# A change to a kernel

A Trainium2 kernel in raw Bass for eight cores. Each change is traced through the code before it is run; then its result is given, and at the end why.

## The inputs

From the reference program:

~~~python
D_MODEL = 1024
BATCH = 8
SEQ = 2048
DEPTH = 4
DEC_BATCH = 128
DEC_SEQ = 8
PAST_LEN = 16384
PAGE_SIZE = 128
POOL_WINDOWS = (2, 4, 8, 16)
N_POOL_GROUPS = len(POOL_WINDOWS)
POOL_GROUP_DIM = D_MODEL // 8
WIDTH_A = N_POOL_GROUPS * POOL_GROUP_DIM
POOL_BUF = max(POOL_WINDOWS) - 1
CHUNK = 128
N_SGU_HEADS = 8
SGU_HEAD_DIM = D_MODEL // N_SGU_HEADS
WIDTH_B = N_SGU_HEADS * SGU_HEAD_DIM
D_FF = 4 * D_MODEL
D_IN = WIDTH_A + 2 * WIDTH_B + 2 * D_MODEL
EPS = 1e-6
kernel_name = "pool_sgu_gated_hybrid_step"
def setup_inputs(seed: int = 0) -> dict:
    key = jax.random.key(seed)
    ks = jax.random.split(key, 24)
    f32 = jnp.float32
    def nrm(k, shape, scale):
        return jax.random.normal(k, shape, f32) * scale
    return {
        "x_prompt": nrm(ks[0], (BATCH, SEQ, D_MODEL), 1.0),
        "x_sample": nrm(ks[1], (DEC_BATCH, DEC_SEQ, D_MODEL), 1.0),
        "state_pool": nrm(ks[2], (DEPTH, DEC_BATCH, POOL_BUF, WIDTH_A), 1.0),
        "w_in": nrm(ks[3], (DEPTH, D_MODEL, D_IN), D_MODEL ** -0.5),
        "w_pool_grp": nrm(ks[4], (DEPTH, N_POOL_GROUPS, POOL_GROUP_DIM, POOL_GROUP_DIM), POOL_GROUP_DIM ** -0.5),
        "pool_scale": 1.0 + nrm(ks[5], (DEPTH, WIDTH_A), 0.1),
        "w_spatial": nrm(ks[6], (DEPTH, N_SGU_HEADS, CHUNK, CHUNK), 0.1),
        "b_spatial": 1.0 + nrm(ks[7], (DEPTH, N_SGU_HEADS, CHUNK), 0.1),
        "ln_v_g": 1.0 + nrm(ks[8], (DEPTH, WIDTH_B), 0.05),
        "ln_v_b": nrm(ks[9], (DEPTH, WIDTH_B), 0.02),
        "w_branch_a": nrm(ks[10], (DEPTH, WIDTH_A, D_MODEL), WIDTH_A ** -0.5),
        "w_branch_b": nrm(ks[11], (DEPTH, WIDTH_B, D_MODEL), WIDTH_B ** -0.5),
        "w_out": nrm(ks[12], (DEPTH, D_MODEL, D_MODEL), D_MODEL ** -0.5),
        "w_up": nrm(ks[13], (DEPTH, D_MODEL, D_FF), D_MODEL ** -0.5),
        "w_down": nrm(ks[14], (DEPTH, D_FF, D_MODEL), D_FF ** -0.5),
        "g_pre_mix": 1.0 + nrm(ks[15], (DEPTH, D_MODEL), 0.05),
        "g_post_mix": 1.0 + nrm(ks[16], (DEPTH, D_MODEL), 0.05),
        "g_pre_ffn": 1.0 + nrm(ks[17], (DEPTH, D_MODEL), 0.05),
        "g_post_ffn": 1.0 + nrm(ks[18], (DEPTH, D_MODEL), 0.05),
    }
~~~

## The kernel

This version passes the check below. Parts that the changes do not touch are left out, as marked.

~~~python
import numpy as np
from contextlib import ExitStack
import concourse.bass as bass
import concourse.mybir as mybir
from concourse.bass_utils import run_bass_kernel_spmd
F32 = mybir.dt.float32
BF16 = mybir.dt.bfloat16
AF = mybir.ActivationFunctionType
ALU = mybir.AluOpType
D = 1024
DEPTH = 4
NCORES = 8
SEQ = 2048
EPS = 1e-6
TMAX = 768
# ... lines 16 to 22 stand in the diff
ENGINES = ("pe", "act", "dve", "pool", "sp")
SL_A, SL_U, SL_V, SL_BA, SL_GA, SL_GB, SL_WO, SL_UP, SL_DN = 0, 1, 3, 5, 6, 8, 12, 14, 22
SL_US = 30
B11, B21, B12, B22 = 0, 2, 4, 6
# ... lines 27 to 33 stand in the diff
class Layer:
    def __init__(self, L):
        self.L, self.bi, self.l = L, L // DEPTH, L % DEPTH
        p0, npr, samp = BLOCKS[self.bi]
        self.npr, self.samp = npr, samp
        self.T = npr + (128 if samp else 0)
        self.NT = self.T // 128
        self.NP = self.NT // 2
        self.H = 128 * self.NP
        self.SBASE = 15 + npr
        self.first, self.last = L == 0, self.l == DEPTH - 1
# ... lines 45 to 51 stand in the diff
        self.mt = [list(range(self.M)), list(range(self.M, self.NT))]
        self.ffn = [(0, self.H), (self.H, self.T - self.H)]
        self.ft = [list(range(self.NP)), list(range(self.NP, self.NT))]
        used = [self.xs(i) for i in range(self.NT)] + ([self.xs(self.NT), SPK] if samp else [])
        self.free = [k for k in range(NX) if k not in used]
    def xs(self, i):
        return (6 * self.bi + i) % NX
    def late(self, i):
        return self.l == 0 and self.bi > 0 and i > 2
    def is_s(self, i):
        return self.samp and i == self.NT - 1
    def half(self, i):
# ... lines 64 to 77 stand in the diff
    return 0.17 + N / 1200.0
def dve_us(N, rate=1):
    return 0.15 + N / 960.0 / rate
SUMMED = {"C22": ["B12-B22"], "Y": ["B21-B11"], "X": ["B11+B22"], "C12": ["B12+B11"], "C21": ["B21+B22"]}
class Plan:
    def __init__(self):
        self.order = {e: [] for e in ENGINES}
        self.clk = {e: 0.0 for e in ENGINES}
# ... lines 86 to 88 left out
        self.free_at = {}
        self.there = {}
# ... lines 91 to 95 left out
    def put(self, e, us, ready, *step):
        end = max(self.clk[e], ready) + us
        self.clk[e] = end - (0.08 if e == "dve" else 0.0)
        self.order[e].append(step)
        self.when[step] = end + (0.26 if e == "pe" else 0.1)
        return self.when[step]
    def dma(self, e, us, lat, *step):
        self.clk[e] += 0.55 if e == "pool" else 0.05
        self.tdma = max(self.clk[e], self.tdma) + us
        self.order[e].append(step)
        return self.tdma + lat
# ... lines 107 to 128 left out
        while self.chains:
            self.advance(min(self.chains, key=lambda c: c[0]))
# ... lines 131 to 142 stand in the diff
        for s in slabs:
            while (L, s) not in self.there:
                self.load_next()
# ... lines 146 to 153 left out
        return [("htc", L, nk, i) for i in tiles]
# ... lines 155 to 206 left out
    def begin(self):
# ... lines 208 to 214 left out
        def first():
# ... lines 216 to 232 left out
        for what in ("cols", "invcnt", "bmask"):
# ... lines 234 to 248 left out
        for half in halves:
# ... lines 250 to 260 left out
        for half in halves:
# ... lines 262 to 275 left out
        for kind, c0, w in segs:
# ... lines 277 to 328 left out
    def up_group(self, y, j, n):
        N = y.ffn[n][1]
        self.need(y.L, SL_UP + j // 4)
        r = self.mm(mm_us(8, N), "up", y.L, j, n, after=self.normed("f", y.L, y.ft[n]))
        r = self.evac(r, N, "up", y.L, j, n)
# ... lines 334 to 344 stand in the diff
        after = {1: self.normed("f", L, y.ft[0]), 2: [("seedb", L, i)], 3: [("seede", L, i), ("tsum", L, 4)],
                 4: [("j22", L, i), ("tsum", L, 4)], 5: [("tsum", L, 1)], 6: [("seedb", L, i), ("tsum", L, 2)],
                 7: [("seede", L, i), ("tsum", L, 3)]}[k]
# ... lines 348 to 356 left out
    def st_relu(self, y, i):
        self.put("act", 0.19 + 2 * y.H * 0.000845, 0.0, "ur", y.L, i)
    def st_squares(self, y, s):
# ... lines 360 to 366 stand in the diff
        for jj in range(3):
            self.up_group(y, jj, 0)
# ... lines 369 to 372 left out
        for i, k in ((3, 1), (1, 2), (2, 2), (3, 2)):
            self.st(y, i, k)
# ... lines 375 to 380 stand in the diff
                self.need_norm("f", L, y.ft[1])
                for jj in range(3):
                    self.up_group(y, jj, 1)
# ... lines 384 to 407 left out
            if 3 < i < NQ - 1:
                self.st(y, i + 1, 1)
# ... lines 410 to 415 stand in the diff
                self.up_tile(y, s)
# ... lines 417 to 431 stand in the diff
        L = 0 if y is None else y.nxt
        if phase == 0:
            self.put("dve", dve_us(1024, 2), 0.0, "wmt", L)
# ... lines 435 to 440 left out
    def layer(self, y):
        L = y.L
# ... lines 443 to 504 left out
        for j in range(8):
# ... lines 506 to 529 left out
            if y.samp and j == 4:
                self.dma("sp", 1.5, 2.0, "svs", L)
# ... lines 532 to 537 stand in the diff
                self.branch_b(y, j, 1)
        for i in range(y.M, y.NT):
# ... lines 540 to 545 left out
    def up_plain(self, y):
        L = y.L
        self.need_norm("f", L, y.ft[0])
# ... lines 549 to 556 stand in the diff
            for jj in range(4):
                self.up_group(y, s8 * 4 + jj, 1)
            if y.nxt is not None:
# ... lines 560 to 567 stand in the diff
        if y.nxt is not None:
            self.dma("sp", 1.5, 2.0, "g", y.nxt, "pre_m")
        for s8 in range(4, 8):
# ... lines 571 to 578 stand in the diff
        for q in halves:
            self.need(y.L, SL_DN + o + q, SL_DN + a + q, SL_DN + b + q)
            self.put("dve", 2.28, 0.0, "wsum", y.L, what, o + q)
    def prod(self, y, name, p, w, parts=range(4)):
        for part in parts:
# ... lines 584 to 587 left out
            after = [{"C22": ("zcopy", y.L, p), "C11": ("yz", y.L, p), "C12": ("xc", y.L, p),
                      "C21": ("wseed", y.L, p)}.get(name)]
            after += [("wsum", y.L, summed, w + q) for summed in SUMMED.get(name, ())]
# ... lines 591 to 598 stand in the diff
            self.pace()
            self.pump()
            r = self.put("pe", mm_us(8, 512), 0.0, "std", y.L, half, part)
# ... lines 602 to 611 left out
    def down(self, y):
        L, NP = y.L, y.NP
# ... lines 614 to 629 left out
        for p in range(NP):
# ... lines 631 to 635 left out
            self.put("act", 0.8, r, "dsq", L, "C22", p)
            if p == 0:
# ... lines 638 to 657 stand in the diff
            r = self.put("dve", 0.69, r, "dog", L, "C11", p)
            self.put("act", 0.8, r, "dsq", L, "C11", p)
# ... lines 660 to 721 left out
    def tick(self, name, inc, *key):
        self.total[name] = self.total.get(name, 0) + inc
        self.table[key] = (name, self.total[name])
        return self.sem[name], inc
    def due(self, engine, *keys):
        out = []
        if not self.dry:
            for key in keys:
                name, value = self.table[key]
                if self.covered.get((engine, name), 0) < value:
                    self.covered[engine, name] = value
                    out.append((self.sem[name], value))
        return out
class Dry:
    def then_inc(self, sem, n):
        return self
# ... lines 738 to 741 left out
class Banks:
    def __init__(self):
        self.of, self.before = {}, {}
# ... lines 745 to 747 left out
    def take(self, freed_by, *key, at=None):
# ... lines 749 to 753 left out
            self.next = (b + 1) % 8
        before = self.tenant.get(b)
# ... lines 756 to 764 stand in the diff
    nc = bass.Bass("TRN2", target_bir_lowering=False, dynamic_dma_scratch_size=8192)
    def din(name, shape):
        return nc.dram_tensor(name, shape, F32, kind="ExternalInput").ap()
    def dout(name, shape):
        return nc.dram_tensor(name, shape, F32, kind="ExternalOutput").ap()
    xp = din("xp", [SEQ, D])
    xs = din("xs", [128, D])
    sp_in = din("sp", [DEPTH, 128, 960])
    wslab = din("wslab", [DEPTH, NSLAB, 128, 4096])
# ... lines 774 to 782 left out
    yp = dout("yp", [SEQ, D])
    ys = dout("ys", [128, D])
# ... lines 785 to 792 stand in the diff
    es = ExitStack()
    with es:
# ... lines 795 to 797 left out
        tick, due = C.tick, C.due
# ... lines 799 to 805 left out
        wslot = [sb(f"wslot{i}", [128, 4096], BF16) for i in range(NSLOT)]
# ... lines 807 to 813 left out
        nb = [sb(f"nb{i}", [128, 512], F32) for i in range(3)]
        hst = [sb(f"hst{i}", [128, 1024], BF16) for i in range(3)]
        sp5b = sb("sp5", [128, 768], F32)
# ... lines 817 to 837 left out
        class View:
            def __init__(self, y):
                T = y.T
# ... lines 841 to 854 left out
                self.P5 = R1[:, 0:8 * y.H].bitcast(BF16).rearrange("p (c t) -> p c t", c=16)
                f32 = R2[:, 0:32 * T].bitcast(F32).rearrange("p (c t) -> p c t", c=32)
                self.og22 = [f32[:, 16 + 4 * p:20 + 4 * p, 0:128] for p in range(y.NP)]
# ... lines 858 to 866 stand in the diff
        spare = R2[:, 32 * TS:32 * TS + 4096].bitcast(F32)
        bb32, vsamp = spare[:, 0:1024], spare[:, 1024:2048]
        gb32 = x[:, LAYERS[8].xs(5), :]
# ... lines 870 to 876 left out
        def og12(y, p):
            return q4(og0[:, 3 + p, :]) if y.last else q4(x[:, y.free[p], 0:512])
# ... lines 879 to 885 stand in the diff
        def up_weights(L, j, c):
            return quarters(L, SL_UP + j // 4)[c // 4, j % 4 // 2][:, c % 4, 128 * (j % 2):128 * (j % 2) + 128]
        def slab(L, s, kc):
# ... lines 889 to 906 stand in the diff
            return views[y.bi].stage[:, i - 3, :] if nk == "m" and y.late(i) else x[:, y.xs(i), :]
        def x_dram(y, i, sample, prompt):
            r0 = BLOCKS[y.bi][0] + 128 * i
            return sample if y.is_s(i) else prompt[r0:r0 + 128, :]
        def spent(L, s):
            y = LAYERS[L]
            if s >= SL_US:
                return [("mm", "st", L, 2 * (s - SL_US) - 1, 3)]
            if s == SL_A:
                return [("mm", "a", L, 1, 3)]
            if s < SL_V:
                return [("mm", "u", L, 1, 4 * (s - SL_U) + 3)]
            if s < SL_BA:
                return [("mm", "v", L, y.NT - (2 if y.early and s == SL_V else 1), s - SL_V)]
            if s == SL_BA:
                return [("mm", "ba", L, 7, 1)]
            if s < SL_GB:
                return [("mm", "ga", L, 4 * (s - SL_GA) + 3, 1)]
            if s < SL_WO:
                return [("mm", "bb" if (s - SL_GB) % 2 else "gb", L, 4 * ((s - SL_GB) // 2) + 3, 1)]
            if s < SL_UP:
                return [("mm", "out", L, y.NT - 1, 3)]
# ... lines 929 to 942 stand in the diff
                banks.before[key] = before
# ... lines 944 to 947 left out
            for kind, L, *k in plan["pe"]:
                y = LAYERS[L]
                V = views[y.bi]
# ... lines 951 to 1078 left out
                elif kind == "up":
# ... lines 1080 to 1088 left out
                    m.then_inc(*tick("matmuls", 1, "mm", "up", L, j, n))
                elif kind == "st":
                    i, prod = k
                    a11, a12, a22, sums, _, _ = quad(L, i)
                    (s, _) = y.quads[i]
                    h, T = V.hT, V.tsum
                    if prod == 1:
                        pacc = bank(("c11", L, i), "A", L, i, at=(at_a, at_f, at_e, at_a)[i] if i < 4 else at_a)
                        w, t, waits = a11, h[:, 0:4, V.lo], [dma_at(L, SL_UP + s)] + [("htc", L, "f", i) for i in y.ft[0]]
                    elif prod == 2:
                        pacc = ps[banks.of["A", L, i]]
# ... lines 1100 to 1115 stand in the diff
                    for v in due("pe", *waits):
                        pe.wait_ge(*v)
# ... lines 1118 to 1121 left out
                    m.then_inc(*tick("matmuls", 1, "mm", "st", L, i, prod))
# ... lines 1123 to 1145 left out
                elif kind == "cm":
# ... lines 1147 to 1154 left out
                    m.then_inc(*tick("matmuls", 1, "mm", "cm", L, h0))
# ... lines 1156 to 1158 left out
                        ptile = bank(("dog", L, "S", hf), "S", L, hf)
# ... lines 1160 to 1167 left out
                elif kind == "dn":
                    name, t, part = k
                    q, k0 = part // 2, 4 * (part % 2)
                    fT, lo, hi = V.fT, V.lo, V.hi
# ... lines 1172 to 1197 left out
                    at, src, wq, summed = {
# ... lines 1199 to 1214 left out
                    m.then_inc(*tick("matmuls", 1, "mm", "dn", L, name, t, part))
                    if name == "C21" and t == y.NP - 1 and part == 3:
                        banks.held.clear()
        def scalar_program(act):
# ... lines 1219 to 1229 left out
            for kind, L, *k in plan["act"]:
                y = LAYERS[L]
                V = views[y.bi]
# ... lines 1233 to 1295 left out
                elif kind == "up":
# ... lines 1297 to 1300 left out
                    copy_out(ps[banks.of["up", L, j, n]][:, 0:N], V.fT[:, j, n0:n0 + N], func=AF.Relu).then_inc(
                        *tick("scalar_out", 1, "ev", "up", L, j, n))
                elif kind == "seedb":
                    (i,) = k
                    before = banks.before["B", L, i]
                    for w in due("act", ("mm", "st", L, i, 1), *([before] if before else [])):
                        act.wait_ge(*w)
                    copy_out(ps[banks.of["A", L, i]][:, 0:y.H], ps[banks.of["B", L, i]][:, 0:y.H]).then_inc(
# ... lines 1309 to 1316 stand in the diff
                    (i,) = k
                    before = banks.before["E", L, i]
                    for w in due("act", ("mm", "st", L, i, 6), *([before] if before else [])):
                        act.wait_ge(*w)
                    copy_out(ps[banks.of["B", L, i]][:, 0:y.H], ps[banks.of["E", L, i]][:, 0:y.H]).then_inc(
                        *tick("scalar_out", 1, "seede", L, i))
                elif kind in ("c11", "c21"):
# ... lines 1324 to 1328 left out
                    copy_out(p[:, 0:y.H], V.fT[:, f, V.lo], func=AF.Relu).then_inc(*tick("scalar_out", 1, kind, L, i))
# ... lines 1330 to 1342 left out
                elif kind == "zcopy":
                    (t,) = k
                    for w in due("act", ("mm", "dn", L, "Z", t, 3), *[("mm", "tp", L, "f", i) for i in range(y.NT)]):
                        act.wait_ge(*w)
# ... lines 1347 to 1354 stand in the diff
                    (t,) = k
                    for w in due("act", ("xyz", L, t), ("dsq", L, "C11", t)):
# ... lines 1357 to 1359 left out
                elif kind == "dsq":
                    name, t = k
                    src, behind, i, ci = {
# ... lines 1363 to 1367 left out
                    square(ps[banks.of[src, L, t]][:, :], i, ci, "dsq", L, name, t).then_inc(*tick("scalar_out", 1, "dsq", L, name, t))
        def sg_read(w, L, j, n):
            return ("ev", "ba", L, j, n) if w == "ga" else ("gated", L, j, n)
        def vector_program(dve):
            def multiply(out, a, b):
                return dve.tensor_tensor(out=out, in0=a, in1=b, op=ALU.mult)
            def add(out, a, b, op=ALU.add):
                return dve.tensor_tensor(out=out, in0=a, in1=b, op=op)
            psc_by, fix_by = {}, {}
            for kind, L, *k in plan["dve"]:
                y = LAYERS[L]
                V = views[y.bi]
# ... lines 1380 to 1408 left out
                elif kind == "pool":
# ... lines 1410 to 1422 left out
                    if what == "sum" and s == 0:
# ... lines 1424 to 1426 left out
                        add(part(tmp[0], -14, wd + 14), ext(-14, wd + 14), ext(-15, wd + 14)).then_inc(
                            *tick("vector_out", 1, "sum", L, n, g, seg, 0))
                    elif what == "sum":
# ... lines 1430 to 1433 left out
                        add(part(oth, lo, wd - lo), part(cur, lo, wd - lo), part(cur, lo - sh, wd - lo)).then_inc(
# ... lines 1435 to 1441 left out
                    elif what == "diff":
# ... lines 1443 to 1448 left out
                        dve.scalar_tensor_tensor(out=out, in0=part(tmp[g % 2], 0, wd), scalar=1.0 / (2 << g), in1=ext(0, wd),
                                                 op0=ALU.mult, op1=ALU.subtract).then_inc(
                            *tick("vector_out", 1, "diff", L, n, g, seg))
                    else:
# ... lines 1453 to 1455 left out
                        add(V.dT[:, g, 0:15], t3x[:, 0:15], ext(0, 15), ALU.subtract).then_inc(
# ... lines 1457 to 1518 left out
                elif kind == "bb":
# ... lines 1520 to 1528 left out
                    add(m2, m2, p).then_inc(*tick("vector_out", 1, "ev", "bb", L, j, n))
# ... lines 1530 to 1536 left out
                elif kind == "xum":
# ... lines 1538 to 1541 left out
                    dve.scalar_tensor_tensor(out=xt, in0=V.og[:, i, :], scalar=stt[:, i, 3:4], in1=xt, op0=ALU.mult,
                                             op1=ALU.add).then_inc(*tick("vector_out", 1, "xum", L, i))
# ... lines 1544 to 1550 left out
                elif kind == "htc":
# ... lines 1552 to 1555 left out
                    dve.tensor_copy(out=V.hT[:, :, i * 128:(i + 1) * 128],
                                    in_=p.rearrange("p (c t) -> p c t", c=8)).then_inc(
                        *tick("vector_out", 1, "htc", L, nk, i))
                elif kind == "ssum":
# ... lines 1560 to 1579 stand in the diff
                    (i,) = k
                    f1, f2 = quad(L, i)[4:]
# ... lines 1582 to 1584 left out
                    add(V.fT[:, f, V.hi], p[:, 0:y.H], sp5[i % 2][:, 0:y.H]).then_inc(*tick("vector_out", 1, kind, L, i))
                elif kind == "up" and y.fast and k[0] > 3:
# ... lines 1587 to 1591 left out
                    multiply(f, f, f).then_inc(*tick("vector_out", 1, "up", L, j, n))
                elif kind == "up":
# ... lines 1594 to 1598 left out
                    multiply(f, f, f).then_inc(*tick("vector_out", 1, "up", L, j, n))
# ... lines 1600 to 1610 left out
                elif kind == "cm":
# ... lines 1612 to 1614 left out
                    add(Cm[:, h0:h0 + 4, :], q4(ps[banks.of["cm", L, h0]][:, :]), par(L)[2][h0 // 4]).then_inc(
                        *tick("vector_out", 1, "cm", L, h0))
                elif kind == "asum":
                    what, c = k
                    f, lo, hi = V.fT, V.lo, V.hi
# ... lines 1620 to 1643 left out
                    m.then_inc(*tick("vector_out", 1, "asum", L, what, c))
                elif kind == "wsum":
                    what, o = k
# ... lines 1647 to 1660 left out
                    add(slot(L, SL_DN + o)[:, :], slot(L, SL_DN + a + q)[:, :], slot(L, SL_DN + b + q)[:, :], op).then_inc(
                        *tick("vector_out", 1, "wsum", L, what, o))
                elif kind == "yz":
# ... lines 1664 to 1666 left out
                    add(hst32[t], ps[banks.of["Y", L, t]][:, :], hst32[t], ALU.subtract).then_inc(
                        *tick("vector_out", 1, "yz", L, t))
                elif kind == "c22c11":
# ... lines 1670 to 1672 left out
                    add(nb[t][:, :], nb[t][:, :], ps[banks.of["Y", L, t]][:, :], ALU.subtract).then_inc(
                        *tick("vector_out", 1, "c22c11", L, t))
                elif kind == "xyz":
# ... lines 1676 to 1679 left out
                    add(p, p, hst32[t]).then_inc(*tick("vector_out", 1, "xyz", L, t))
                elif kind == "xc":
# ... lines 1682 to 1685 left out
                    add(p, p, nb[t][:, :]).then_inc(*tick("vector_out", 1, "xc", L, t))
                elif kind == "dog":
                    name, t = k
                    src, behind, hf, out = {
# ... lines 1690 to 1695 left out
                        dve.wait_ge(*w)
                    if L and name in ("C22", "S"):
# ... lines 1698 to 1706 stand in the diff
                            dve.wait_ge(*w)
                    multiply(out, q4(ps[banks.of[src, L, t]][:, :]), q4(gpost[:, 512 * hf:512 * hf + 512])).then_inc(
                        *tick("vector_out", 1, "dog", L, name, t))
                elif kind == "xuf":
# ... lines 1711 to 1717 left out
                    for hf, (src, made) in enumerate(parts):
# ... lines 1719 to 1721 left out
                        dve.scalar_tensor_tensor(out=xt, in0=src, scalar=stt[:, i, 3:4], in1=xt, op0=ALU.mult,
                                                 op1=ALU.add).then_inc(
                            *tick("vector_out", 1, *(("xuf", L, i) if hf else ("xuf0", L, i))))
        def gpsimd_program(pool):
# ... lines 1726 to 1729 left out
            for kind, L, *k in plan["pool"]:
                y = LAYERS[L]
                if kind == "const":
                    (what,) = k
                    out = {"ident": ident16, "tril": trilT, "rep": rep16}[what]
                    pool.dma_start(out=out[:], in_=consts[what]).then_inc(*tick(what + "_in", 16, "const", what))
# ... lines 1736 to 1758 stand in the diff
                elif kind == "par":
                    raw16, lnb16, _ = par(L)
# ... lines 1761 to 1773 left out
                elif kind == "nrs":
# ... lines 1775 to 1777 left out
                    plus_eps(stt[:, i, 5:6], stt[:, i, 4:5]).then_inc(*tick("gpsimd_out", 1, "neps", L, nk, i))
                    for w in due("pool", ("neps", L, nk, i)):
                        pool.wait_ge(*w)
                    rsqrt(stt[:, i, 5:6]).then_inc(*tick("gpsimd_out", 1, "nrs", L, nk, i))
                elif kind == "vrs":
# ... lines 1783 to 1785 left out
                    plus_eps(vrs[:, i:i + 1], vmv[:, i, 1:2]).then_inc(*tick("gpsimd_out", 1, "veps", L, i))
                    for w in due("pool", ("veps", L, i)):
                        pool.wait_ge(*w)
                    rsqrt(vrs[:, i:i + 1]).then_inc(*tick("gpsimd_out", 1, "vrs", L, i))
                elif kind in ("mrs", "frs"):
                    (i,) = k
                    if kind == "mrs":
                        sums = [("osq", L, i, 0), ("osq", L, i, 1)]
                    elif i < y.NP:
                        sums = [("dsq", L, "C11", i), ("dsq", L, "C12", i)]
                    elif i < 2 * y.NP:
                        sums = [("dsq", L, "C21", i - y.NP), ("dsq", L, "C22", i - y.NP)]
                    else:
                        sums = [("dsq", L, "S", 0), ("dsq", L, "S", 1)]
                    for w in due("pool", *sums):
                        pool.wait_ge(*w)
                    plus_eps(stt[:, i, 2:3], stt[:, i, 0:1]).then_inc(*tick("gpsimd_out", 1, kind + "e", L, i))
                    for w in due("pool", (kind + "e", L, i)):
                        pool.wait_ge(*w)
                    pool.tensor_tensor(out=stt[:, i, 3:4], in0=stt[:, i, 1:2], in1=stt[:, i, 2:3], op=ALU.add).then_inc(
# ... lines 1806 to 1808 left out
                    rsqrt(stt[:, i, 3:4]).then_inc(*tick("gpsimd_out", 1, kind, L, i))
                elif kind == "svs":
# ... lines 1811 to 1819 left out
                    m.then_inc(*tick("gpsimd_out", 1, "svs", L, j))
        def sync_program(sp):
            def x_free(y, i):
                if y.bi == 0:
                    return []
                z = LAYERS[y.L - 1]
# ... lines 1826 to 1832 stand in the diff
                    (i,) = k
                    for w in due("sp", *x_free(y, i)):
# ... lines 1835 to 1853 stand in the diff
                        sp.wait_ge(*w)
                    sp.dma_start(out=views[y.bi].stage[:, i - 3, :], in_=x_dram(y, i, xs, xp)).then_inc(
                        *tick(f"late_in{i - 3}", 16, "xstage", L, i))
                elif kind == "g":
# ... lines 1858 to 1866 left out
                    out, sem = (gpre, "gpre_in") if what[:3] == "pre" else (gpost, "gpost_in")
                    sp.dma_start(out=out[:], in_=gammas[what][y.l:y.l + 1, :].broadcast_to([128, 1024])).then_inc(
                        *tick(sem, 16, "g", L, what))
                elif kind == "sconst":
                    (what,) = k
                    out = {"cols": colsb[:], "invcnt": invcnt[:].rearrange("p g w -> p (g w)"), "bmask": bmask[:]}[what]
                    sp.dma_start(out=out, in_=consts[what]).then_inc(*tick(what + "_in", 16, "sconst", what))
# ... lines 1874 to 1914 left out
                elif kind == "ystore":
# ... lines 1916 to 1918 left out
                    sp.dma_start(out=x_dram(y, i, ys, yp), in_=x[:, y.xs(i), :]).then_inc(
# ... lines 1920 to 1958 left out
        for half in range(2):
# ... lines 1960 to 1996 left out
        sp = state_pool[:, 16 * c:16 * (c + 1)].reshape(DEPTH, 16, 15, 4, 128)
# ... lines 1998 to 2010 left out
~~~

## The check

Each version is built for the chip and then run in the instruction-level simulator with its race detector on. The run must end, and the outputs must be finite and agree with the reference within bounds. A version can fail by a data race, a semaphore race, a deadlock, NaN or inf, wrong values, a read of memory that it has not written, or a refusal by the build. The simulator fills memory that was never written with NaN and refuses most reads of bytes that still belong to an earlier tile. The race detector takes semaphore waits and drains, with what follows from them, as order. Queue order serves between TensorE's matmuls and transposes, except in the row-tile case below; on another engine it does not order a compute instruction's write after an earlier compute instruction's read, whatever the distance. It also counts as data races, when nothing orders them, two engines on one PSUM bank and 32-partition quadrant, reads included; two matmuls from different row tiles of one tiling mode into one bank and quadrant; and two Pool instructions in which different Q7 cores both read or both write the same 16 partitions, the cores being counted from each operand's start partition. A wait on an engine's compute instruction covers its earlier compute instructions. Most reads of SBUF or PSUM bytes last written under another tensor's name are refused, padding included.

## Change 1, to the kernel above

~~~diff
--- before.py
+++ after.py
@@ -16,7 +16,7 @@
 BLOCKS = [(0, 768, False), (768, 768, False), (1536, 512, True)]
 NSLAB = 30
 NQ = 14
-NSUM = 10
+FAST_BLOCKS = (0, 1)
 NSLOT = 8
 AW = 896
 NX = 9
@@ -27,7 +27,9 @@
 MIX_ORDER = list(range(SL_UP))
 EARLY_ORDER = [SL_V, SL_A, SL_U, SL_U + 1, SL_V + 1] + list(range(SL_BA, SL_UP))
 FIRST_ORDER = [0, 1, 2, 3, 4, 6, 5] + list(range(7, SL_UP))
-UP_READING = [SL_UP] + [s + k for k in range(1, 8) for s in (SL_UP, SL_US)]
+UP_FIRST = [SL_US + 1, SL_UP + 1, SL_UP, SL_UP + 2, SL_UP + 3, SL_US + 2, SL_UP + 4, SL_UP + 5, SL_UP + 6, SL_US + 3,
+            SL_UP + 7, SL_US + 4]
+UP_SPENT = [SL_UP] + [s + k for k in range(1, 8) for s in (SL_US, SL_UP)]
 DN_ORDER = [SL_DN + q for q in (6, 7, 4, 5, 2, 3, 0, 1)]
 DN_FIRST = [SL_DN + q for q in (6, 7, 4, 5, 2, 0, 3, 1)]
 DN_LAST = [SL_DN + q for q in (0, 1, 6, 7, 4, 5, 2, 3)]
@@ -45,7 +47,7 @@
         self.nxt = L + 1 if L + 1 < DEPTH * len(BLOCKS) else None
         self.nsamp = self.nxt is not None and BLOCKS[self.nxt // DEPTH][2]
         self.early = samp and self.l > 0
-        self.fast = self.bi == 1
+        self.fast = self.bi in FAST_BLOCKS
         self.M = 3 if self.l == 0 else self.NP
         self.quads = [(k, j) for k in range(1, 8) for j in range(2)]
         self.mix = [(0, 128 * self.M), (128 * self.M, self.T - 128 * self.M)]
@@ -64,14 +66,18 @@
         return 0 if i < self.M else 1
 SPK = (6 * 2 + 6) % NX
 LAYERS = [Layer(L) for L in range(DEPTH * len(BLOCKS))]
-def layer_loads(L):
+def layer_slabs(L):
     y = LAYERS[L]
-    return ((FIRST_ORDER if y.first else EARLY_ORDER if y.early else MIX_ORDER)
-            + (UP_READING if y.fast else list(range(SL_UP, SL_DN))) + (DN_LAST if y.last else (DN_FIRST, DN_ORDER, DN_LAST)[y.bi]))
-LOADS = [(L, s) for L in range(len(LAYERS)) for s in layer_loads(L)]
+    mix = FIRST_ORDER if y.first else EARLY_ORDER if y.early else MIX_ORDER
+    dn = DN_LAST if y.last else (DN_FIRST, DN_ORDER, DN_LAST)[y.bi]
+    if not y.fast:
+        return [mix + list(range(SL_UP, SL_DN)) + dn] * 2
+    return [mix + UP_FIRST + [dn[0], SL_US + 5, dn[1], SL_US + 6, dn[2], SL_US + 7] + dn[3:], mix + UP_SPENT + dn]
+LOADS, SPENT = [[(L, s) for L in range(len(LAYERS)) for s in layer_slabs(L)[k]] for k in range(2)]
 LOAD_AT = {ls: n for n, ls in enumerate(LOADS)}
-def kept(L, s):
-    return LAYERS[L].fast and s in (SL_DN + B11, SL_DN + B11 + 1)
+SLOT_OF = {ls: n for n, ls in enumerate(LOADS[:NSLOT])}
+for n, ls in enumerate(LOADS[NSLOT:]):
+    SLOT_OF[ls] = SLOT_OF[SPENT[n]]
 def mm_us(n, N):
     return n * (N / 2400.0 + 0.0025)
 def act_us(N):
@@ -131,12 +137,13 @@
     def load_next(self):
         if self.loaded < len(LOADS):
             L, s = LOADS[self.loaded]
-            self.there[L, s] = self.dma("pool", 3.4 if s >= SL_US or kept(L, s) else 4.3 if LAYERS[L].fast and SL_UP < s < SL_DN else 5.7, 2.0, "slab", L, s)
+            self.there[L, s] = 0.0 if s >= SL_US else self.dma("pool", 5.7, 2.0, "slab", L, s)
             self.loaded += 1
     def pace(self):
         while self.loaded < len(LOADS) and self.clk["pool"] <= self.clk["pe"] + 6.0:
             n = self.loaded
-            if n >= NSLOT and self.free_at.get(LOADS[n - NSLOT], 1e9) > self.clk["pe"]:
+            made = LOADS[n][1] >= SL_US
+            if n >= NSLOT and not made and self.free_at.get(SPENT[n - NSLOT], 1e9) > self.clk["pe"]:
                 return
             self.load_next()
     def need(self, L, *slabs):
@@ -334,11 +341,10 @@
         if j % 4 == 3 and not y.fast:
             self.put("dve", dve_us(4 * N, 2), r, "up", y.L, j, n)
         self.pump(False)
-    def make_sums(self, y, k, half):
-        self.need(y.L, SL_UP + k)
-        for form in ((1, 3), (2, 4))[half]:
-            self.put("dve", 0.68, 0.0, "ssum", y.L, k, form)
-            self.dma("sp", 0.85, 2.0, "sstore", y.L, k, form)
+    def make_sums(self, y, k, forms):
+        self.need(y.L, SL_UP + k, SL_US + k)
+        for form in forms:
+            self.put("dve", 0.68, self.there[y.L, SL_UP + k], "ssum", y.L, k, form)
     def st(self, y, i, k):
         L, (s, j) = y.L, y.quads[i]
         self.need(L, SL_UP + s, *([SL_US + s] if k in (3, 5, 6, 7) else []))
@@ -360,7 +366,8 @@
         self.put("dve", dve_us(4 * y.T, 2), 0.0, "up", y.L, 4 * s + 3, 1)
     def down_sums(self, y, k):
         self.put("dve", dve_us(4 * y.H, 2), 0.0, "asum", y.L, "P5", k)
-        self.put("dve", dve_us(4 * y.H, 2), 0.0, "asum", y.L, "D2", k)
+        if y.NP == 2:
+            self.put("dve", dve_us(4 * y.H, 2), 0.0, "asum", y.L, "D2", k)
     def up_fast(self, y):
         L = y.L
         self.need_norm("f", L, y.ft[0])
@@ -375,6 +382,7 @@
         self.need_norm("f", L, range(2 * y.NP))
         for k in range(1, 5):
             self.put("dve", dve_us(4 * y.H, 2), 0.0, "tsum", L, k)
+        self.make_sums(y, 2, (1, 3, 2, 4))
         whole = 2 if y.samp else 0
         for i, (s, j) in enumerate(y.quads):
             if i == whole:
@@ -410,6 +418,8 @@
             self.st(y, i, 3)
             if j:
                 self.release(L, SL_US + s)
+            if 1 < s < 7:
+                self.make_sums(y, s + 1, (3, 4) if j else (1, 2))
             if 2 < i < NQ - 1:
                 self.st(y, i + 1, 5)
             if y.samp and j and s > 1:
@@ -417,15 +427,16 @@
             if i == whole + 1:
                 for n in range(2):
                     self.put("dve", dve_us(4 * y.ffn[n][1], 2), 0.0, "up", L, 3, n)
-            if j == 0 and i:
+            if j and s > 1:
                 self.st_squares(y, s - 1)
-            if j and s > 4:
-                self.down_sums(y, 4 * (s - 5))
+            if j == 0 and s > 5:
+                self.down_sums(y, 4 * (s - 6))
             if y.nxt is not None and i > 2 and i % 2 == 0:
                 self.prep(y, i // 2 - 2)
         self.st(y, NQ - 1, 4)
         self.release(L, SL_UP + 7)
         self.st_relu(y, NQ - 1)
+        self.down_sums(y, 8)
         self.st_squares(y, 7)
         self.down_sums(y, 12)
     def prep(self, y, phase):
@@ -532,6 +543,8 @@
         self.release(L, SL_BA, SL_GA + 1)
         for j in range(8):
             self.branch_b(y, j, 0)
+            if y.fast and j > 5:
+                self.make_sums(y, 1, (2, 4) if j > 6 else (1, 3))
         for i in range(y.M):
             self.out_proj(y, i)
             for j in (((0, 1), (2, 3), (4, 5, 6, 7)) if y.M == 3 else ((0, 1, 2), (3, 4, 5, 6, 7)))[i]:
@@ -549,8 +562,6 @@
         for s8 in range(4):
             for jj in range(4):
                 self.up_group(y, s8 * 4 + jj, 0)
-                if y.bi == 0 and s8 in (1, 2) and jj % 2:
-                    self.make_sums(y, s8, jj // 2)
         self.release(L, SL_WO, SL_WO + 1)
         self.need_norm("f", L, y.ft[1])
         for s8 in range(4):
@@ -560,8 +571,6 @@
                 self.prep(y, s8)
                 if s8 == 3:
                     self.prep(y, 4)
-            if y.bi == 0:
-                self.make_sums(y, 3 + s8 // 2, s8 % 2)
             self.release(L, SL_UP + s8)
         self.drain()
         self.dma("sp", 1.5, 2.0, "g", L, "post_f")
@@ -571,8 +580,6 @@
             for jj in range(4):
                 for n in range(2):
                     self.up_group(y, s8 * 4 + jj, n)
-                if y.bi == 0 and s8 < 7 and jj % 2:
-                    self.make_sums(y, s8 + 1, jj // 2)
             self.release(L, SL_UP + s8)
             self.down_sums(y, 4 * (s8 - 4))
     def wsum(self, y, o, a, b, what, halves=(0, 1)):
@@ -591,8 +598,8 @@
             r = self.put("pe", mm_us(4, 512), max(self.when.get(k, 0.0) for k in after), "dn", y.L, name, p, part)
         self.pump(False)
         return r
-    def asums(self, y, what):
-        for k in range(0, 16, 4):
+    def asums(self, y, what, chunks=range(0, 16, 4)):
+        for k in chunks:
             self.put("dve", dve_us(4 * y.H, 2), 0.0, "asum", y.L, what, k)
     def std_tile(self, y, half):
         for part in range(4):
@@ -638,20 +645,21 @@
                 self.asums(y, "D1")
         if NP == 3:
             self.wsum(y, B21, B21, B11, "B21-B11", (1,))
-            self.wsum(y, B22, B11, B22, "B11+B22")
+            self.asums(y, "D2")
+            self.wsum(y, B22, B11, B22, "B11+B22", (0,))
         if NP == 3:
             for part in range(3):
                 for p in range(NP):
                     self.prod(y, "Y", p, B21, (part,))
-        if y.bi == 0:
-            for q in range(2):
-                self.dma("sp", 3.4, 2.0, "keep", L, q)
         for p in range(NP):
             r = self.prod(y, "Y", p, B21, (3,) if NP == 3 else range(4))
             self.put("dve", 0.69, r, "yz", L, p)
             if p == 0 and NP == 2:
                 self.wsum(y, B12, B12, B22, "B12+B11")
-        self.asums(y, "G")
+        self.asums(y, "G", (0, 4))
+        if NP == 3:
+            self.wsum(y, B22, B11, B22, "B11+B22", (1,))
+        self.asums(y, "G", (8, 12))
         for p in range(NP):
             r = self.prod(y, "C11", p, B11)
             self.put("dve", 0.69, r, "c22c11", L, p)
@@ -756,9 +764,9 @@
         self.tenant[b] = freed_by
         self.of[key] = b
         return b, before
-SEMAPHORES = (["kept0", "kept1", "matmuls", "scalar_out", "vector_out", "gpsimd_out", "slab0b", "gpre_in", "gpost_in", "raw_in", "lnb_in", "late_in0", "late_in1", "late_in2",
+SEMAPHORES = (["matmuls", "scalar_out", "vector_out", "gpsimd_out", "slab0b", "gpre_in", "gpost_in", "raw_in", "lnb_in", "late_in0", "late_in1", "late_in2",
                "bsp0_in", "bsp1_in", "wpg_in", "state_in", "lng_rows", "lnb_rows", "spp_out", "sps_out", "svs_out"]
-              + [f"slab_in{k}" for k in range(NSLOT)] + [f"sums_out{k}" for k in range(NSUM)] + [f"x_in{k}" for k in range(NX)] + [f"y_out{k}" for k in range(NX)]
+              + [f"slab_in{k}" for k in range(NSLOT)] + [f"x_in{k}" for k in range(NX)] + [f"y_out{k}" for k in range(NX)]
               + [f"{c}_in" for c in ("ident", "tril", "rep", "cols", "invcnt", "bmask")])
 OUTPUTS = ["spp_out", "sps_out", "svs_out"] + [f"y_out{k}" for k in range(NX)]
 def build():
@@ -785,8 +793,6 @@
     spp = dout("spp", [DEPTH, 128, 60])
     sps = dout("sps", [DEPTH, 128, 960])
     svs = dout("svs", [DEPTH, 128, D])
-    b11_kept = nc.dram_tensor("b11_kept", [DEPTH, 2, 128, 4096], BF16, kind="Internal").ap()
-    up_sums = nc.dram_tensor("up_sums", [DEPTH, 8, 128, 4096], BF16, kind="Internal").ap()
     plan = Plan().make()
     hst_seq = [k[1:] for k in plan["act"] if k[0] == "nsq"]
     hst_before = {hst_seq[n]: hst_seq[n - 3] if n >= 3 else None for n in range(len(hst_seq))}
@@ -858,9 +864,6 @@
                 self.lo, self.hi = slice(0, y.H), slice(y.H, 2 * y.H)
                 f0, f1 = LAYERS[y.L + 1].free[0], LAYERS[y.L + 1].free[-1] + 1
                 free = x[:, f0:f1, :].rearrange("p a f -> p (a f)").bitcast(BF16)
-                half = [free[:, 1024 * u:1024 * u + 1024] for u in range(2 * len(LAYERS[y.L + 1].free))]
-                nb16 = [b[:, :].bitcast(BF16) for b in nb]
-                self.ssum = half[0::2] + nb16[0:1] + half[1::2] + [sp5b[:, 0:512].bitcast(BF16)] + nb16[1:3]
                 self.tsum = free[:, 0:16 * y.H].rearrange("p (k c t) -> p k c t", k=4, c=4)
         views = [View(LAYERS[DEPTH * b]) for b in range(len(BLOCKS))]
         TS = BLOCKS[2][1] + 128
@@ -879,7 +882,7 @@
         def ogs(y):
             return q4(og0[:, 5, :]) if y.last else q4(x[:, y.free[0], 512:1024])
         def slot(L, s):
-            return wslot[LOAD_AT[L, s] % NSLOT]
+            return wslot[SLOT_OF[L, s]]
         def quarters(L, s):
             w = slot(L, s)[:, :].rearrange("p (q c n) -> p q c n", q=4, c=4)
             return {(0, 0): w[:, 0], (1, 0): w[:, 1], (1, 1): w[:, 2], (0, 1): w[:, 3]}
@@ -889,18 +892,14 @@
             return slot(L, s)[:, :].rearrange("p (k n) -> p k n", k=kc)
         def dma_at(L, s):
             return ("slab", L, s)
+        def slab_sums(L, s):
+            return slot(L, SL_US + s)[:, :].rearrange("p (k c n) -> p k c n", k=4, c=4)
         def quad(L, i):
             (s, j) = LAYERS[L].quads[i]
-            w, sums = quarters(L, SL_UP + s), slot(L, SL_US + s)[:, :].rearrange("p (k c n) -> p k c n", k=4, c=4)
+            w, sums = quarters(L, SL_UP + s), slab_sums(L, s)
             n = slice(128 * j, 128 * j + 128)
             return (w[0, 0][:, :, n], w[1, 0][:, :, n], w[1, 1][:, :, n], [sums[:, k, :, n] for k in range(4)],
                     4 * s + j, 4 * s + 2 + j)
-        def sum_unit(s, form):
-            return 4 * (s - 1) + (1, 3, 2, 4).index(form)
-        def sums_stored(L, *units):
-            return [("sstore", L, *sum_at(max(n for n in range(28) if n % NSUM == u))) for u in units]
-        def sum_at(n):
-            return n // 4 + 1, (1, 3, 2, 4)[n % 4]
         def up_done(y):
             return [("mm", "st", y.L, NQ - 1, 4)] + ([("mm", "ut", y.L, 7)] if y.samp else []) if y.fast else [("mm", "up", y.L, 31, 1)]
         def norm_in(y, nk, i):
@@ -929,14 +928,14 @@
             if s < SL_DN:
                 k = s - SL_UP
                 if not y.fast:
-                    return [("mm", "up", L, 4 * k + 3, 1)] + ([("ssum", L, k, 4)] if k and y.bi == 0 else [])
+                    return [("mm", "up", L, 4 * k + 3, 1)]
                 return ([("mm", "st", L, 2 * k - 1, 4)] + ([("mm", "ut", L, k)] if y.samp else []) if k
                         else [("mm", "up", L, 3, 1)])
             w, q = (s - SL_DN) // 2 * 2, (s - SL_DN) % 2
             name = {B11: "C11", B22: "X", B12: "C12", B21: "C21"}[w]
             return ([("mm", "dn", L, name, y.NP - 1, 3)]
                     + ([("wsum", L, "B21+B22", B21 + q)] if w == B22 else [])
-                    + ([("keep", L, q)] if w == B11 and y.bi == 0 else []))
+                    + ([("wsum", L, "B11+B22", B22 + q)] if w == B11 else []))
         def tensor_program(pe):
             def bank(freed_by, *key, at=None):
                 b, before = banks.take(freed_by, *key, at=at)
@@ -1100,16 +1099,16 @@
                         w, t, waits = a12, h[:, 4:8, V.lo], [("seedb", L, i)]
                     elif prod == 5:
                         pacc = bank(("sp5", L, i), "F", L, i, at=at_f)
-                        w, t, waits = sums[0], T[:, 0], [dma_at(L, SL_US + s), ("tsum", L, 1)]
+                        w, t, waits = sums[0], T[:, 0], [("ssum", L, s, 1), ("tsum", L, 1)]
                     elif prod == 6:
                         pacc = ps[banks.of["B", L, i]]
-                        w, t, waits = sums[1], T[:, 1], [("seedb", L, i), ("tsum", L, 2)]
+                        w, t, waits = sums[1], T[:, 1], [("ssum", L, s, 2), ("seedb", L, i), ("tsum", L, 2)]
                     elif prod == 7:
                         pacc = ps[banks.of["B", L, i]]
-                        w, t, waits = sums[2], T[:, 2], [("seede", L, i), ("tsum", L, 3)]
+                        w, t, waits = sums[2], T[:, 2], [("ssum", L, s, 3), ("seede", L, i), ("tsum", L, 3)]
                     elif prod == 3:
                         pacc = ps[banks.of["E", L, i]]
-                        w, t, waits = sums[3], h[:, 4:8, V.hi], [("seede", L, i)] + [("htc", L, "f", i) for i in range(2 * y.NP)]
+                        w, t, waits = sums[3], h[:, 4:8, V.hi], [("ssum", L, s, 4), ("seede", L, i)] + [("htc", L, "f", i) for i in range(2 * y.NP)]
                     else:
                         pacc = ps[banks.of["B", L, i]]
                         w, t, waits = a22, T[:, 3], [("j22", L, i), ("tsum", L, 4)]
@@ -1309,8 +1308,7 @@
                         *tick("scalar_out", 1, "seedb", L, i))
                 elif kind == "sp5":
                     (i,) = k
-                    for w in due("act", ("mm", "st", L, i, 5), *([("j12", L, i - 2)] if i > 1 else []),
-                                 *(sums_stored(L - 1, 7) if L == DEPTH and i == 0 else [])):
+                    for w in due("act", ("mm", "st", L, i, 5), *([("j12", L, i - 2)] if i > 1 else [])):
                         act.wait_ge(*w)
                     copy_out(ps[banks.of["F", L, i]][:, 0:y.H], sp5[i % 2][:, 0:y.H]).then_inc(*tick("scalar_out", 1, "sp5", L, i))
                 elif kind == "seede":
@@ -1347,8 +1345,7 @@
                     copy_out(ps[banks.of["Z", L, t]][:, :], hst32[t]).then_inc(*tick("scalar_out", 1, "zcopy", L, t))
                 elif kind == "c22copy":
                     (t,) = k
-                    for w in due("act", ("dog", L, "C22", t), ("xuf", L - 1, LAYERS[L - 1].NP + t) if L else ("cm", 0, 4),
-                                 *([] if y.bi else sums_stored(L, (3, 8, 9)[t]))):
+                    for w in due("act", ("dog", L, "C22", t), ("xuf", L - 1, LAYERS[L - 1].NP + t) if L else ("cm", 0, 4)):
                         act.wait_ge(*w)
                     copy_out(ps[banks.of["Z", L, t]][:, :], nb[t][:, :]).then_inc(*tick("scalar_out", 1, "c22copy", L, t))
                 elif kind == "wseed":
@@ -1560,20 +1557,23 @@
                     s, form = k
                     w = quarters(L, SL_UP + s)
                     a11, a12, a21, a22 = w[0, 0], w[1, 0], w[0, 1], w[1, 1]
-                    n = sum_unit(s, form)
-                    u = [V.ssum[sum_unit(s, f) % NSUM].rearrange("p (c n) -> p c n", c=4) for f in range(1, 5)]
-                    for v in due("dve", dma_at(L, SL_UP + s), *([("sstore", L, *sum_at(n - NSUM))] if n >= NSUM else []),
+                    u = slab_sums(L, s)
+                    for v in due("dve", dma_at(L, SL_UP + s), *spent(*SPENT[LOAD_AT[L, SL_US + s] - NSLOT]),
                                  *([("ssum", L, s, form // 2)] if form in (2, 4) else [])):
                         dve.wait_ge(*v)
-                    a, b, op = ((a21, a22, ALU.add), (u[0], a11, ALU.subtract), (a11, a21, ALU.subtract),
-                                (a12, u[1], ALU.subtract))[form - 1]
-                    add(u[form - 1], a, b, op).then_inc(*tick("vector_out", 1, "ssum", L, s, form))
+                    a, b, op = ((a21, a22, ALU.add), (u[:, 0], a11, ALU.subtract), (a11, a21, ALU.subtract),
+                                (a12, u[:, 1], ALU.subtract))[form - 1]
+                    add(u[:, form - 1], a, b, op).then_inc(*tick("vector_out", 1, "ssum", L, s, form))
                 elif kind == "tsum":
                     (n,) = k
                     h, T = V.hT, V.tsum
                     b11, b12, b21, b22 = h[:, 0:4, V.lo], h[:, 0:4, V.hi], h[:, 4:8, V.lo], h[:, 4:8, V.hi]
                     for w in due("dve", *[("htc", L, "f", i) for i in range(2 * y.NP)], *([("tsum", L, n - 1 if n < 4 else 2)] if n in (2, 4) else [])):
                         dve.wait_ge(*w)
+                    if y.l == 0 and y.bi:
+                        z = LAYERS[L - 1]
+                        for w in due("dve", *[("ystore", L - 1, i) for i in range(z.NT) if z.xs(i) in y.free]):
+                            dve.wait_ge(*w)
                     a, b = ((b12, b11), (b22, T[:, 0]), (b22, b12), (b21, T[:, 1]))[n - 1]
                     add(T[:, n - 1], a, b, ALU.subtract).then_inc(*tick("vector_out", 1, "tsum", L, n))
                 elif kind in ("j22", "j12"):
@@ -1698,9 +1698,6 @@
                         z = LAYERS[L - 1]
                         for w in due("dve", ("xuf", L - 1, z.NP + t if name == "C22" else z.NT - 1)):
                             dve.wait_ge(*w)
-                    if y.bi == 0 and name == "C22":
-                        for w in due("dve", *sums_stored(L, t)):
-                            dve.wait_ge(*w)
                     if y.l == 0 and y.bi and name in ("C22", "S"):
                         z = LAYERS[L - 1]
                         for w in due("dve", *[("ystore", L - 1, i) for i in range(z.NT) if z.xs(i) in y.free]):
@@ -1736,23 +1733,14 @@
                 elif kind == "slab":
                     (s,) = k
                     n = LOAD_AT[L, s]
-                    for w in due("pool", *(spent(*LOADS[n - NSLOT]) if n >= NSLOT else [])):
+                    for w in due("pool", *(spent(*SPENT[n - NSLOT]) if n >= NSLOT else [])):
                         pool.wait_ge(*w)
-                    out, src = wslot[n % NSLOT][:, :], up_sums[y.l, s - SL_US] if s >= SL_US else wslab[y.l, s]
-                    if kept(L, s):
-                        src = b11_kept[y.l, s - SL_DN - B11]
-                        for w in due("pool", ("keep", y.l, s - SL_DN - B11)):
-                            pool.wait_ge(*w)
-                    if s >= SL_US:
-                        for w in due("pool", *[("sstore", y.l, s - SL_US, form) for form in range(1, 5)]):
-                            pool.wait_ge(*w)
+                    out, src = slot(L, s)[:, :], wslab[y.l, s]
                     if n == 0:
                         for w in due("pool", ("xload", 0, 3)):
                             pool.wait_ge(*w)
                         out, src = [a.rearrange("p (k n) -> p k n", k=8)[:, :, 0:256] for a in (out, src)]
-                    if y.fast and SL_UP < s < SL_DN:
-                        out, src = out[:, 0:3072], src[:, 0:3072]
-                    pool.dma_start(out=out, in_=src).then_inc(*tick(f"slab_in{n % NSLOT}", 16, "slab", L, s))
+                    pool.dma_start(out=out, in_=src).then_inc(*tick(f"slab_in{SLOT_OF[L, s]}", 16, "slab", L, s))
                 elif kind == "slab0b":
                     out, src = [a.rearrange("p (k n) -> p k n", k=8)[:, :, 256:512] for a in (wslot[0][:, :], wslab[0, 0])]
                     pool.dma_start(out=out, in_=src).then_inc(*tick("slab0b", 16, "slab0b"))
@@ -1826,7 +1814,7 @@
                 there = [t for t in range(z.NT) if z.xs(t) == y.xs(i)]
                 return ([("ystore", z.L, t) for t in there] if there
                         else [("xuf", z.L - 1, z.NP + p) for p in range(z.NP)]
-                              + (up_done(z) if z.bi else sums_stored(z.L, i, 4 + i)))
+                              + up_done(z))
             for kind, L, *k in plan["sp"]:
                 y = LAYERS[L]
                 if kind == "xload":
@@ -1835,19 +1823,6 @@
                         sp.wait_ge(*w)
                     sp.dma_start(out=x[:, y.xs(i), :], in_=x_dram(y, i, xs, xp)).then_inc(
                         *tick(f"x_in{y.xs(i)}", 16, "xload", y.bi, i))
-                elif kind == "sstore":
-                    s, form = k
-                    for w in due("sp", ("ssum", L, s, form)):
-                        sp.wait_ge(*w)
-                    u = sum_unit(s, form) % NSUM
-                    sp.dma_start(out=up_sums[y.l, s, :, 1024 * form - 1024:1024 * form], in_=views[y.bi].ssum[u]).then_inc(
-                        *tick(f"sums_out{u}", 16, "sstore", L, s, form))
-                elif kind == "keep":
-                    (q,) = k
-                    for w in due("sp", dma_at(L, SL_DN + B11 + q)):
-                        sp.wait_ge(*w)
-                    sp.dma_start(out=b11_kept[y.l, q], in_=slot(L, SL_DN + B11 + q)[:, :]).then_inc(
-                        *tick(f"kept{q}", 16, "keep", L, q))
                 elif kind == "xstage":
                     (i,) = k
                     for w in due("sp", ("mm", "dn", L - 1, "C12", LAYERS[L - 1].NP - 1, 3)):
~~~

### Trace

1. Diff in order.
 - Constants: `FAST_BLOCKS = (0, 1)`, `UP_FIRST`, `UP_SPENT`; `NSUM` goes.
 - `fast` now covers block 0 (L 0–3).
 - `LOADS`/`SPENT` become two orders; `SLOT_OF` names slots 0–7.
 - Planner: `US` slabs are "made", not loaded; `make_sums` has no store.
 - `down_sums`: D2 only for `NP == 2`.
 - `up_fast`: sums for s+1 in the loop; squares and P5 moved. `branch_b`: sums for slab 1. `up_plain`: sums removed.
 - `down`: D2, half of `B11+B22` and G moved; `keep` removed.
 - Semaphores `kept*`, `sums_out*`, two DRAM tensors and `V.ssum` removed.
 - `slot` uses `SLOT_OF`; `spent` rewritten for UP and B11.
 - `st` waits on `ssum`; `sp5`, `c22copy` and `dog` lose `sums_stored`.
 - `ssum` writes the slot; `tsum` gains `ystore` waits; the slab DMA is whole; `x_free` uses `up_done`.

2. Lengths. A fast layer loads 14 mix + 12 `UP_FIRST` + 6 interleaved + 5 `dn[3:]` = 37. SPENT is 14 + 15 + 8 = 37. The lists stay aligned.

3. Is `SLOT_OF[SPENT[n]]` always defined? Positions within a fast layer: 14 US1, 15 UP1, 16 UP0, 17 UP2, 18 UP3, 19 US2, 20 UP4, 21 UP5, 22 UP6, 23 US3, 24 UP7, 25 US4, 26 dn0, 27 US5, 28 dn1, 29 US6, 30 dn2, 31 US7, 32–36 dn3–7. Spent from 14: UP0, US1, UP1, US2, UP2, … US7, UP7, dn0–7. So 22 UP6 takes UP0's slot, 23 US3 US1's, 24 UP7 UP1's, 25 US4 US2's, 26 dn0 UP2's, 27 US5 US3's, 28 dn1 UP3's, 29 US6 US4's, 30 dn2 UP4's, 31 US7 US5's, 33 dn4 US6's, 35 dn6 US7's, 36 dn7 UP7's. Each donor was placed earlier. Positions 14–21 take mix[6..13], and the next layer's mix[0..7] takes dn0–7.

4. Can a DVE sum overwrite a slot still read? `ssum` waits `spent(*SPENT[LOAD_AT[L, SL_US + s] - NSLOT])`. For US1 that is mix[6], `("mm","ga",L,3,1)`, or BA's `("mm","ba",L,7,1)` in layer 0. For US2 it is mix[11], `bb 7,1`. For US3 it is `st(1,3)`, and for US7 `st(9,3)`. Product 3 is where the code releases US, after products 5, 6 and 7 of that quad, as the placement of `release(L, SL_US + s)` indicates. Earlier DVE writes and reads of US1 are covered too: PE waited on every `ssum` form before those matmuls.

5. Can a DMA overwrite UP k while DVE sums read it? UP k is spent at `st(2k-1,4)`. Quad 2k-2 waits forms 1–4 (products 5, 6, 7, 3), and PE's later product 4 follows. The order goes DVE → PE → Pool. The dropped `("ssum", L, k, 4)` term belonged to the plain path, which no longer makes sums.

6. Is quarter a21 present? `ssum` reads `w[0, 1]`, columns 3072–4095. The cut `out[:, 0:3072]` is deleted and the whole slab arrives. Each US region `u[:, form-1]` is written before its product waits on it. Form 2 waits form 1 and form 4 waits form 2, through `form // 2`; so the DVE read-after-write has its semaphore. Both inputs start at partition 0, bf16 in SBUF.

7. Does in-order queueing deadlock? `make_sums` for slab 1 in `branch_b` (j = 6, 7) needs position 15, which waits GA+1, `ga 7,1`; the release just before shows it issued. Slab 2 before the loop needs position 19: mix[9..11], all past. At i=2, slab 3 needs position 23; UP6 waits `up 3,1`, whose matmul falls in lines not printed, though its DVE square is placed at i = `whole + 1` = 1. At i=4, slab 4 reaches UP7, waiting `st(1,4)`. At i=10, slab 7 reaches dn2, waiting `st(7,4)`. Each precedes the point of use, and no DVE wait names a later PE step. PE's `st(4,5)` issued at i=3 waits `ssum 3,1`, which DVE got at i=2; forms 3 and 4 come at i=3 ahead of it.

8. `slab_in` counts. Only real loads tick `slab_in{SLOT_OF}`. A slot's next DMA waits for its tenant's matmuls, which waited for the previous 16, so two DMAs never share a count in flight. Made tenants add nothing, and no wait still asks `dma_at` of a US slab in `st`.

9. Block 0 and `tsum`. Free slots are 6, 7, 8: 3·1024 fp32 = 6144 bf16 = 16·384, an exact fit. Writes follow `htc f`, which comes after every earlier `xuf` through the x chain. For L=4, free is 3, 4, 5, which held block 0's outputs 3–5; the added `ystore` wait closes that. Block 1's x tiles 0–2 go to slots 6–8: `x_free` waits `xuf(2, …)` and `up_done(LAYERS[3])` = `st(13,4)`, the last `tsum` reader.

10. Removed waits. `dog C22`, `c22copy` and `sp5` waited for stores out of x halves, `nb` and `sp5b`. No sum is kept there now, so those readers are gone. In block 0 `dog` may overwrite `tsum`, but it waits on `dn` matmuls, which cover all earlier PE reads, for the Trainium skill states that matmuls complete in program order.

11. Squares and P5. `st_squares(s-1)` runs at j=1, s>1: slab 4 at s=5. P5 chunk 0 (f chunks 0–3 and 16–19) runs at s=6, j=0, after it; chunk 4 at s=7, j=0, after slab 5 at s=6; chunk 8 after the loop, where slab 6 was squared at s=7, j=1; chunk 12 after slab 7.

12. D2 after D1 for NP 3. Which f block does it overwrite? The `asum` body and its waits are not printed. The outputs follow Strassen: Z over P5, C22 with B12-B22, Y with B21-B11, C21 with B21+B22. D2 naturally feeds C21, the last product, so computing it before Y's matmuls is early enough. Could `og22` in fT be written before D2 reads? The removed `sums_stored(L, t)` shows C22's `dog` going to an x half, not there.

13. `B11+B22` half 1 moves behind part of G, still before C11 and X. B12+B11 for NP 3 is not in the printed region before it. A release of B11 ahead of this read would be a race, but `spent` for B11 now adds `("wsum", L, "B11+B22", B22 + q)`, which also covers the earlier DVE read for B21-B11. `keep` is gone with its term.

14. Weighing. No printed line yields a fault. The riskiest new access is DVE's write of sums into a ring slot, closed by the `spent(*SPENT[…])` wait. What remains is the unprinted D2 dependency, unprinted uses of the old load list, and a little more bf16 rounding in block 0, on a path that block 1 already takes. The forecast is a pass.

Verdict before the run: it passes the check (chance of passing: 77 in 100).

### Result

The version passed the check. It also gave the right result on a Trainium2 chip.

## Why change 1 passed

A near version failed with a data race:

~~~text
RaceCondition: Single-core race (core 0)
WRITE(wslot5) without proper synchronization with prior op READ(wslot5) which is DVE instruction #1281, but this WRITE is only synchronized with DVE instructions through #1278. The current op is SDMA packets on SWDGE queue 0 (qPoolDynamic) engines 0,1,2,3,4,5,6,7,8,9,10,11,12,13,14,15 (#140 on engine 0).
Prior Instruction I-32801 : DVE TensorTensor out=[dt.bfloat16@wslot2_set:[[4096, 128], [1, 4096]]] in=[dt.bfloat16@wslot5_set:[[4096, 128], [1, 4096]], dt.bfloat16@wslot2_set:[[4096, 128], [1, 4096]]] op=AluOpType.add  update:S[s_vector_out]++1
[cut]
~~~

From that version to this one:

~~~diff
--- before.py
+++ after.py
@@ -935,5 +935,6 @@
             name = {B11: "C11", B22: "X", B12: "C12", B21: "C21"}[w]
             return ([("mm", "dn", L, name, y.NP - 1, 3)]
-                    + ([("wsum", L, "B21+B22", B21 + q)] if w == B22 else []))
+                    + ([("wsum", L, "B21+B22", B21 + q)] if w == B22 else [])
+                    + ([("wsum", L, "B11+B22", B22 + q)] if w == B11 else []))
         def tensor_program(pe):
             def bank(freed_by, *key, at=None):
~~~

The easiest place to break was B11's weight slot. In `down`, for `NP == 3`, `self.wsum(y, B22, B11, B22, "B11+B22", (1,))` now runs after the `yz` steps and `self.asums(y, "G", (0, 4))`. Before the change both halves ran ahead of Y, so a later `yz` covered them. Block 0 also waited for `("keep", L, q)`, now removed.

The next load into that slot waits for `spent`. C11's last matmul alone does not order this sum: the plan gives C11 only `("yz", y.L, p)`.

The near version lacked `("wsum", L, "B11+B22", B22 + q)`. Its message fits exactly: DVE #1281 adds wslot5 and wslot2 into wslot2, which is B11 half 1 added into B22 half 1 (`SLOT_OF` puts them in slots 5 and 2 in layer 3, whose `DN_LAST` order frees B11 first), and the slab DMA into wslot5 was ordered only through #1278. The three-instruction gap fits the last `yz` (likely #1278), two G sums, then the sum. In the passing version the added term makes Pool wait for the sum before the DMA writes.

The rule that decides, from the message and the code: a slot's next load must wait for every reader of it, the DVE sum as well as the matmul.

The trace in hindsight. The forecast was right. Step 13 decided it: it saw half 1 move behind part of G, said an early release of B11 "would be a race", and closed it with the new `wsum` term in `spent`, the only line the near version lacks.

The 37-entry lists, the donors of positions 22 to 31, the `st` indices and 6144 = 16·384 all recount.

Step 12 rests on left-out lines: "D2 naturally feeds C21" and where the C22 product is written are guesses. Step 11's f chunks likewise need the unprinted `asum` body. Step 14 ranked the ring-slot sums above B11 as the risk. The pass settles its doubts about D2 order, old list uses and rounding for this check; the chip gave the right result too.

To carry over. When a weight sum that reads a ring slot is moved past the vector step that the slot's last matmul waits for, check that the slot's release names that sum, or a later vector step, as well as the matmul.
